# A change to a kernel

A Trainium2 kernel in raw Bass. Each change is traced through the code before it is run; then its result is given, and at the end why.

## The inputs

From the reference program:

~~~python
D_MODEL = 1024
BATCH = 1
SEQ = 512
DEPTH = 2
DEC_BATCH = 8
DEC_SEQ = 4
PAST_LEN = 2048
PAGE_SIZE = 128
N_EVEN = (DEPTH + 1) // 2
N_ODD = DEPTH // 2
WINDOW = 128
ATTN_HEADS = 8
KV_HEADS = 2
HEAD_DIM = 64
ATTN_WIDTH = ATTN_HEADS * HEAD_DIM
KV_WIDTH = KV_HEADS * HEAD_DIM
ROT_DIM = HEAD_DIM // 4
ROPE_THETA = 500000.0
S5_GROUP = 16
S5_WIDTH = D_MODEL // 2
S5_GROUPS = S5_WIDTH // S5_GROUP
S5_STATE = 64
EVEN_IN = ATTN_WIDTH + 2 * KV_WIDTH + S5_WIDTH
EVEN_MIX = ATTN_WIDTH + S5_WIDTH
ML_HEADS = 8
ML_DV = D_MODEL // ML_HEADS
ML_DK = ML_DV // 2
ML_CHUNK = 64
ML_QK = ML_HEADS * ML_DK
ML_WIDTH = ML_HEADS * ML_DV
ODD_IN = 2 * ML_QK + 2 * ML_WIDTH + 2 * ML_HEADS
D_FF = -(-8 * D_MODEL // (3 * 256)) * 256
EPS = 1e-6
kernel_name = 'hybrid_swa_s5_mlstm_step'
~~~

The reference program's inputs, by name, type and shape:

~~~text
x_prompt: float32 [1, 512, 1024]
x_sample: float32 [8, 4, 1024]
cache_k: float32 [1, 8, 128, 2, 64]
cache_v: float32 [1, 8, 128, 2, 64]
state_ssm_re: float32 [1, 8, 32, 64]
state_ssm_im: float32 [1, 8, 32, 64]
state_mlstm_c: float32 [1, 8, 8, 64, 128]
state_mlstm_n: float32 [1, 8, 8, 64]
state_mlstm_m: float32 [1, 8, 8]
norm_mix: float32 [2, 1024]
norm_ffn: float32 [2, 1024]
w_in_even: float32 [1, 1024, 1280]
q_norm: float32 [1, 64]
k_norm: float32 [1, 64]
attn_sinks: float32 [1, 8]
s5_a_re: float32 [1, 32, 64]
s5_a_im: float32 [1, 32, 64]
s5_log_dt: float32 [1, 32, 64]
s5_b_re: float32 [1, 32, 64, 16]
s5_b_im: float32 [1, 32, 64, 16]
s5_c_re: float32 [1, 32, 16, 64]
s5_c_im: float32 [1, 32, 16, 64]
s5_d: float32 [1, 32, 16]
s5_w_glu: float32 [1, 512, 512]
s5_b_glu: float32 [1, 512]
w_out_even: float32 [1, 1024, 1024]
w_in_odd: float32 [1, 1024, 3088]
ml_b_i: float32 [1, 8]
ml_b_f: float32 [1, 8]
ml_out_norm: float32 [1, 1024]
w_out_odd: float32 [1, 1024, 1024]
w_gate: float32 [2, 1024, 2816]
w_up: float32 [2, 1024, 2816]
w_down: float32 [2, 2816, 1024]
~~~

## The kernel

This version passes the check below. Parts that the changes do not touch are left out, as marked.

~~~python
import numpy as np
import concourse.bass as bass
from concourse import mybir
from concourse.alu_op_type import AluOpType as ALU
F32 = mybir.dt.float32
F32R = mybir.dt.float32r
ACT = mybir.ActivationFunctionType
AX = mybir.AxisListType
P = 128
D = 1024
DC = D // P
LP = 512
# ... lines 13 to 20 left out
QG = QH // KVH
# ... lines 22 to 33 left out
NEG = -1e30
# ... lines 35 to 37 left out
def constant_tables():
# ... lines 39 to 49 left out
    half = HD // 8
# ... lines 51 to 79 left out
    st = np.arange(LS)
    same = st[:, None] // NT == st[None, :] // NT
    cs = np.full((P, LS), NEG, f)
    cs[:LS] = np.where(same & (st[:, None] <= st[None, :]), 0, NEG)
    t["sample_causal"] = cs
# ... lines 85 to 113 left out
    def sync(self):
        for name, sem in self.open.items():
            self.eng.wait_ge(sem, self.count[name])
        self.open = {}
# ... lines 118 to 191 left out
def load_panels(K, sp, g, dmas, start=0, end=None):
# ... lines 193 to 207 left out
def split_lo(K, dve, g, s, i):
    dve.wait_ge(K.hi_ready[s], g.n[s] + i + 1)
    dve.tensor_tensor(K.wlo[s][:, 0:g.kc, :], K.wraw[s][:, 0:g.kc, :], K.whi[s][:, 0:g.kc, :].bitcast(F32),
                      ALU.subtract).then_inc(K.lo_ready[s], 1)
# ... lines 212 to 226 left out
        if after is not None and s in after.slots:
# ... lines 228 to 289 left out
def split_x_lo(K, dve, norm, chunks=range(DC)):
    for m in chunks:
        dve.wait_ge(K.sem("x_hi"), DC * norm + m + 1)
        dve.scalar_tensor_tensor(K.xl[:, m, :], K.resid[:, m, :], K.gains[:, norm, m:m + 1],
                                 K.xh[:, m, :].bitcast(F32), ALU.mult, ALU.subtract).then_inc(K.sem("x_lo"), 1)
def wait_x(K, pe, norm):
    return lambda k: pe.wait_ge(K.sem("x_lo"), DC * norm + k + 1)
def cmul(st, eng, s, out_r, out_i, ar, ai, br, bi, tmp):
    st(eng.tensor_tensor(out_r, ar, br, ALU.mult), s)
    st(eng.tensor_tensor(tmp, ai, bi, ALU.mult), s)
    st(eng.tensor_tensor(out_i, ar, bi, ALU.mult), s)
    st.sync()
    st(eng.tensor_tensor(out_r, out_r, tmp, ALU.subtract), s)
    st.sync()
    st(eng.tensor_tensor(tmp, ai, br, ALU.mult), s)
    st.sync()
    st(eng.tensor_tensor(out_i, out_i, tmp, ALU.add), s)
# ... lines 307 to 348 left out
def even_buffers(K):
    nc = K.nc
    B = K.ev = Product()
    r = Region(nc, K.scratch_at)
    area = r.at
    B.yh, B.yl = r("ev_yh", [P, DC, T], F32R), r("ev_yl", [P, DC, T], F32R)
    x = Region(nc, area)
    B.xs = Region(nc, area)("ev_xs", [P, 5, D])
    xi_at = x.at
    x_im = x("s5_x_i", [P, NPAIR, NSUB])
    B.X = [Region(nc, 24576 + 128 + T * 4)("s5_x_r", [P, NPAIR, NSUB]), x_im]
    e_at = x.at
    B.E = [x(f"s5_e_{c}", [P, NPAIR, P]) for c in "ri"]
    late = Region(nc, e_at)
    B.R = [late(f"s5_r_{c}", [P, NPAIR, NSUB]) for c in "ri"]
    B.decay = late("s5_decay", [P, NPAIR, NSUB])
    B.tp = late("s5_tp", [P, NPAIR, NSUB])
    B.rot = [x(f"s5_rot_{c}", [P, NPAIR, NSUB]) for c in "ri"]
    t_at = x.at
    B.f_tmp = x("s5_f_tmp", [P, NPAIR // 2, SUB + 1, S5H])
    B.XS = [x(f"s5_xs_{c}", [P, NPAIR, NB]) for c in "ri"]
# ... lines 370 to 372 left out
    B.kt, B.cos_q = late("s5_kt", [P, NPAIR // 4, P]), late("at_cos_q", [P, T])
    B.c_in = [early(f"s5_c_in_{c}", [P, 4, 2, S5P]) for c in "ri"]
    B.par_in = early("s5_par_in", [P, P])
    B.e_tmp = Region(nc, r.at)("s5_e_tmp", [P, NPAIR, SUB, S5H])
    B.proj = r("ev_proj", [P, NH // 2 + 1, T])
    f_at = r.at
    B.F = [r(f"s5_f_{c}", [P, NPAIR, SUB + 1, S5H]) for c in "ri"]
    g_at = r.at
    B.G = r("s5_g", [P, S5G, P])
    B.eb = [B.G[:, 0:NPAIR, :], B.G[:, NPAIR:2 * NPAIR, :]]
    u_at = r.at
    B.U = r("s5_u", [P, S5G, NB + NSUB + NB])
    early = Region(nc, u_at)
    B.b_in = [early(f"s5_b_in_{c}", [P, NPAIR, S5H]) for c in "ri"]
    B.gn = early("ev_gn", [4 * DC, P])
    h_at = r.at
    B.H = [r(f"s5_h_{c}", [P, NPAIR, NB + 1 + NSUB]) for c in "ri"]
    B.ub = Region(nc, h_at)("s5_ub", [P, 4, SUB * NS])
    early = Region(nc, h_at)
    B.junk, B.diag = early("ev_junk", [P, D]), early("ev_diag", [P, T])
    late = Region(nc, h_at)
    B.bbd = [late(f"s5_bbd_{c}", [P, NPAIR, 2 * S5H]) for c in "ri"]
    assert late.at <= r.at
    B.f_tmp2 = late("s5_f_tmp2", [P, NPAIR // 2, SUB + 1, S5H])
    assert late.at <= r.at
    B.pw = [r(f"s5_pw_{c}", [P, NPAIR, SUB + 1]) for c in "ri"]
    B.bb = [r(f"s5_bb_{c}", [P, NPAIR, S5H]) for c in "ri"]
    B.small, B.par = r("s5_small", [P, 18, NPAIR]), r("s5_par", [P, 3 * NPAIR])
    ct_at = r.at
    B.ct = [r(f"s5_ct_{c}", [P, NPAIR, S5H]) for c in "ri"]
    late = Region(nc, ct_at)
    B.h_nat = [late(f"s5_h_nat_{c}", [P, P]) for c in "ri"]
    B.fin_s = [late(f"s5_fin_s_{c}", [P, NB, NPAIR]) for c in "ri"]
    B.npw = r("s5_npw", [P, NPAIR, SUB + 1])
    B.fin_p, B.t8 = r("s5_fin_p", [P, 2, NPAIR]), r("s5_t8", [P, NPAIR, NB])
    B.d_in, B.b_glu = r("s5_d_in", [P, NPAIR // 4]), r("s5_b_glu_t", [P, 4])
    B.stat = r("ev_stat", [P, 5])
    B.g_qk, B.nsink, B.nsink_s = r("at_g_qk", [P, 2]), r("at_nsink", [P, QH]), r("at_nsink_s", [P, KVH])
    assert r.at <= 229368, r.at
    B.rot_tmp = K.ssum[:].rearrange("p t -> p t")[:, 0:LP].rearrange("p (j k) -> p j k", j=NPAIR)
    B.rot_w = K.sq[:, 0:5 * NPAIR].rearrange("p (x j a) -> p x j a", x=5, a=1)
    late = Region(nc, f_at)
    B.wg = late("s5_wg", [P, 4, 512])
    late = Region(nc, f_at + NPAIR * (SUB + 1) * S5H * 4)
    B.o_glu = [late(f"s5_o{x}", [P, T]) for x in range(2)]
    B.sg = [late(f"s5_sg{x}", [P, T]) for x in range(2)]
    assert late.at <= g_at
    B.up = [Region(nc, g_at + m * 4096)(f"s5_up{m}", [P, T]) for m in range(4)]
    y_at = [area + 4 * T * 4, area + 4 * T * 4 + 4096, area + 12 * T * 4, 24576 + 128 + T * 4]
    B.Y = [Region(nc, y_at[m])(f"s5_y{m}", [NS, SUB, P]) for m in range(4)]
    a = Region(nc, K.xh_at)
    B.kc, B.vc = a("at_kc", [P, NB, P]), a("at_vc", [P, NB, P])
    B.sband_in = Region(nc, a.at)("at_sband_in", [P, NB * WIN + LS])
    B.sband = a("at_sband", [P, NB * WIN + LS], F32R)
    B.qs, B.ptn = a("at_qs", [P, QG, LS]), [a(f"at_ptn{x}", [LS, P]) for x in range(2)]
    B.kc_in = Region(nc, a.at)("at_kc_in", [P, NB, P])
    B.pms = [a(f"at_ps{x}", [P, NB * WIN + LS]) for x in range(2)]
    B.pm = [Region(nc, a.at - 4224)("at_p0", [P, QG, 2 * P]), a("at_p1", [P, QG, 2 * P])]
    B.pts = [Region(nc, a.at + 4096 * x)(f"at_pts{x}", [P, NB, P]) for x in range(2)]
    B.pt = [a(f"at_pt{x}", [P, 2, 512]) for x in range(2)]
    assert a.at <= K.panels_at
    tails = [Region(nc, K.panels_at + n * FH * P * 4 + DC * P * 4) for n in range(6)]
    B.k_nat = [tails[0]("at_k_a", [P, 3, P]), tails[1]("at_k_b", [P, 2, P])]
    B.v_nat = [tails[2]("at_v_a", [P, 3, P]), tails[3]("at_v_b", [P, 2, P])]
    B.mx, B.nm = (tails[1]("at_" + n, [P, UN, QG]) for n in ("mx", "nm"))
    B.dk, B.es = (tails[3]("at_" + n, [P, UN, QG]) for n in ("dk", "es"))
    B.sw = [tails[4](f"at_swap_{n}", [P, P]) for n in "kq"]
    B.den, B.inv = tails[4]("at_den", [P, UN, QG]), tails[4]("at_inv", [P, 44])
    B.band_in = Region(nc, tails[5].at)("at_band_in", [P, 2 * P])
    B.band, B.identr = tails[5]("at_band", [P, 2 * P], F32R), tails[5]("at_identr", [P, P], F32R)
    tails = [Region(nc, K.panels_at + n * FH * P * 4 + DC * P * 4) for n in range(6)]
    B.c_sum, B.p_sum = tails[0]("s5_c_sum", [P, NPAIR, S5H]), tails[2]("s5_p_sum", [P, NPAIR, SUB + 1])
    B.b_dif, B.b_sum = (tails[n](f"s5_b_{m}", [P, NPAIR, S5H]) for n, m in ((1, "dif"), (3, "sum")))
    B.sq = Region(nc, 16512 + -(-K.places["head_back"][0] * 4 // 64) * 64)("at_sq", [P, T])
    B.u_d = nc.dram_tensor("u_scratch", [512, SUB * NS], F32, kind="Internal").ap()
    B.k_d = nc.dram_tensor("kernel_scratch", [S5H, S5G * P], F32, kind="Internal").ap()
def phase_even(K, block):
    nc, I, O, sem, ps, B = K.nc, K.I, K.O, K.sem, K.ps, K.ev
    proj, F, G, U, H, X, XS, E, R, rot, decay = B.proj, B.F, B.G, B.U, B.H, B.X, B.XS, B.E, B.R, B.rot, B.decay
    pw, npw, bb, ct, eb, sm = B.pw, B.npw, B.bb, B.ct, B.eb, small_rows(B.small)
# ... lines 453 to 455 left out
    S = {n: sem("e_" + n) for n in (
        "const", "par_in", "gn_in", "x_in0", "x_in1", "x_in2", "x_in3", "s5_in", "tab", "par_t", "gn_t", "gains", "small", "act", "x_t", "stat", "sln",
        "sinv", "diag", "bc", "rms", "c_t", "ct", "bb", "lam", "powers", "eb", "uz", "et", "e", "u_out", "u_in", "xpe", "xsb", "rot", "f", "f2", "ktp",
        "ktc", "ktd", "k_out", "idd", "zero", "g_in", "h_in", "h_t", "h0", "hz", "r", "scan", "h", "dec", "fin", "fin_t", "fin_sb", "hx",
        "bz", "ype", "ya", "yd", "yt", "up", "wg", "gelu", "glu", "sig", "o", "shi", "slo", "out", "misc",
        "cache", "band", "parts", "sq", "ssq", "ms", "rc", "inv", "swg", "vt", "v", "kct", "kc", "kt", "kn", "kb", "k", "swap", "qc", "cosg", "rs", "rope",
        "qs", "sc", "ns", "nm", "dk", "mx", "ex", "es", "den", "rd", "p", "t", "pa", "pd", "pv", "hi", "lo")}
# ... lines 463 to 482 left out
    def output_factors(half):
        js = slice(half * NPAIR // 2, (half + 1) * NPAIR // 2)
        sh = [P, NPAIR // 2, SUB + 1, S5H]
        return ([F[x][:, js] for x in range(2)],
                [ap[:, js].unsqueeze(2).broadcast_to(sh) for ap in (ct[0], ct[1], B.c_sum)],
                [ap[:, js].unsqueeze(3).broadcast_to(sh) for ap in (pw[0], npw, B.p_sum)])
# ... lines 489 to 494 left out
    def split_lo_of(dve, p):
        s, i = p % 2, p // 2
        dve.wait_ge(K.hi_ready[s], g.n[s] + i + 1)
        dve.tensor_tensor(K.wlo[s][:, 0:DC, :], K.wraw[s][:, 0:DC, :], K.whi[s][:, 0:DC, :].bitcast(F32),
                          ALU.subtract).then_inc(K.lo_ready[s], 1)
# ... lines 500 to 508 left out
        for n in tiles:
            eng.dma_start(B.k_d[:, n * 512:(n + 1) * 512], B.kt[n * S5H:(n + 1) * S5H].rearrange("p a x -> p (a x)"))                .then_inc(S["k_out"], 16)
    def kernel_to_g(eng, subs):
        kd_v = B.k_d.rearrange("h (g x) -> h g x", x=P)
        eng.wait_ge(S["k_out"], 128)
        eng.wait_ge(S["zero"], 2)
        for s in subs:
            row = SUB - 1 - s
            eng.dma_start(G[row * S5H:(row + 1) * S5H, :, s * S5H:P], kd_v[:, :, 0:P - s * S5H]).then_inc(S["g_in"], 16)
    @block.sync
    def _(sp):
        dmas = even_panel_dmas(K)
        def load(p):
            s, i = p % 2, p // 2
            if i:
                sp.wait_ge(K.lo_ready[s], g.n[s] + i)
            for dst, src in dmas(p):
                sp.dma_start(dst, src).then_inc(K.raw_ready[s], 16)
        x_v = I["x_prompt"][0].rearrange("(n p) d -> p n d", p=P)
        def quarter(n):
            sp.dma_start(B.xs[:, 0:4, n * 256:(n + 1) * 256], x_v[:, :, n * 256:(n + 1) * 256]).then_inc(S[f"x_in{n}"], 16)
        quarter(0)
        sp.dma_start(B.xs[0:LS, 4, :], I["x_sample"].rearrange("b t d -> (b t) d")).then_inc(S["x_in0"], 16)
        load(0)
        quarter(1)
        quarter(2)
        load(1)
        quarter(3)
        for x, nm_ in enumerate(("re", "im")):
            sp.dma_start(B.b_in[x][:], I["s5_b_" + nm_][0].rearrange("(j two) p h -> (two p) j h", two=2)).then_inc(S["s5_in"], 16)
            cv = I["s5_c_" + nm_][0].rearrange("g h p -> (g h) p").rearrange("(m q) p -> q m p", q=P)
            for two in range(2):
                sp.dma_start(B.c_in[x][:, :, two, :], cv).then_inc(S["s5_in"], 16)
        skip, last = K.places["head_back"], K.places["band"][0]
        sp.dma_start(K.cst[:, P:skip[0]], I["tables"][:, P:skip[0]]).then_inc(S["tab"], 16)
        sp.dma_start(K.cst[:, skip[1]:last], I["tables"][:, skip[1]:last]).then_inc(S["tab"], 16)
        sp.dma_start(B.band_in[:], K.table_dram("band")).then_inc(S["band"], 16)
        load(2)
        dv = I["s5_d"][0].rearrange("(m a two) h -> m two h a", m=4, two=2)
        for n in range(8):
            sp.dma_start(B.d_in[n * S5H:(n + 1) * S5H, :], dv[n // 2, n % 2], allow_slow_non_contiguous=True).then_inc(S["misc"], 16)
        sp.dma_start(B.b_glu[:], I["s5_b_glu"][0].rearrange("(m p) -> p m", p=P), allow_slow_non_contiguous=True)\
            .then_inc(S["misc"], 16)
        for x, n in enumerate(("q_norm", "k_norm")):
            for two in range(2):
                sp.dma_start(B.g_qk[rows(two), x:x + 1], I[n].rearrange("a d -> d a")).then_inc(S["misc"], 16)
        sp.dma_start(B.nsink[:], I["attn_sinks"][0].partition_broadcast(P)).then_inc(S["misc"], 16)
        sv = I["attn_sinks"].rearrange("a (kv c) -> a c kv", c=QG)
        for c in range(QG):
            sp.dma_start(B.nsink_s[c * LS:(c + 1) * LS, :], sv[0, c].partition_broadcast(LS),
                         allow_slow_non_contiguous=True).then_inc(S["misc"], 16)
        load(3)
        load(4)
        for m in range(4):
            taken(sp, m)
            sp.dma_start(B.u_d[m * P:(m + 1) * P, :], B.ub[:, m, :]).then_inc(S["u_out"], 16)
            if m < 3:
                load(5 + m)
        u_rows(sp, range(0, SUB // 2))
        load(8)
        load(9)
        sp.wait_ge(S["f"], 1)
        sp.wait_ge(S["f2"], 5)
        for x, nm_ in enumerate(("re", "im")):
            sp.dma_start(B.h_nat[x][:], I["state_ssm_" + nm_][0].rearrange("b (j two) p -> (b j) (two p)", two=2))\
                .then_inc(S["h_in"], 16)
        load(10)
        load(11)
        kernel_out(sp, range(0, 8))
        kernel_to_g(sp, range(0, SUB))
        panel_ended(sp, 8)
        panel_ended(sp, 9)
        sp.dma_start(B.kc_in[:], I["cache_k"][0].rearrange("b w h d -> w b (h d)")).then_inc(S["cache"], 16)
        sp.dma_start(B.sband_in[:], K.table_dram("sample_band")).then_inc(S["cache"], 16)
        sp.dma_start(B.vc[:], I["cache_v"][0].rearrange("b w h d -> w b (h d)")).then_inc(S["cache"], 16)
        for o, x in ((9, "cache_k"), (10, "cache_v")):
            sp.dma_start(O[o][0, :, 0:WIN - NT], I[x][0, :, NT:WIN]).then_inc(S["out"], 16)
        sp.wait_ge(S["kn"], 3)
        sp.wait_ge(S["v"], 3)
        sp.dma_start(O[2][0, 0].rearrange("w h d -> w (h d)"), B.k_nat[1][:, 0, :]).then_inc(S["out"], 16)
        sp.dma_start(O[3][0, 0].rearrange("w h d -> w (h d)"), B.v_nat[1][:, 0, :]).then_inc(S["out"], 16)
        sp.wait_ge(S["ype"], 4)
        sp.dma_start(B.wg[:], I["s5_w_glu"][0].rearrange("(k p) n -> p k n", p=P)).then_inc(S["wg"], 16)
        def sample_out(b):
            for o, t in ((9, B.k_nat[1][b * NT:(b + 1) * NT, 1, :]), (10, B.v_nat[1][b * NT:(b + 1) * NT, 1, :])):
                sp.dma_start(O[o][0, b, WIN - NT:WIN].rearrange("w h d -> w (h d)"), t).then_inc(S["out"], 16)
        sp.wait_ge(S["fin_sb"], 3)
        fin_pt = B.t8[0:32].rearrange("p j b -> p (j b)")
        for x in range(2):
            sp.dma_start(O[4 + x][0, 0].rearrange("(j two) p -> j (two p)", two=2), fin_pt[16 * x:16 * x + 16, :]).then_inc(S["out"], 16)
            sp.dma_start(O[11 + x][0].rearrange("b (j two) p -> (b j) (two p)", two=2), B.h_nat[x][:]).then_inc(S["out"], 16)
        for p in range(12, EVEN_PANELS + 2):
            load(p)
            if p < 16:
                sample_out(2 * (p - 12))
                sample_out(2 * (p - 12) + 1)
        sp.wait_ge(S["out"], 16 * 24)
        sp.wait_ge(S["slo"], 4)
        odd_loads(K, sp)
    @block.tensor
    def _(pe):
        def panel(p, k0=0, k1=DC, a=(K.xh, K.xl), before=None, order=range(DC)):
            s, i = p % 2, p // 2
            if k0 == 0:
                pe.wait_ge(K.lo_ready[s], g.n[s] + i + 1)
                if p in (1, 2):
                    pe.wait_ge(sem("resid_prompt"), DC)
                    pe.wait_ge(sem("resid_sample"), DC)
                elif p:
                    taken(pe, {3: 0, 4: 1, EVEN_OUT: EVEN_OUT - 1, EVEN_OUT + 1: EVEN_OUT - 2}.get(p, p - 2))
            b = acc_bank(p)
            for n in range(k0, k1):
                k = order[n]
                if before is not None:
                    before(k)
                for w, x, start, stop in ((K.whi, a[0], n == 0, False), (K.whi, a[1], False, False),
                                          (K.wlo, a[0], False, n == DC - 1)):
                    for h in range(2):
                        ins = pe.matmul(ps[:, b + h, 0:HT], w[s][:, k, :], x[:, k, h * HT:(h + 1) * HT],
                                        start=start, stop=stop)
            if k1 == DC:
                ins.then_inc(K.panel_done[s], 1)
        pe.wait_ge(S["const"], 16)
        pe.wait_ge(S["gn_in"], 64)
# ... lines 633 to 643 left out
        x_chunk(0)
        pe.wait_ge(S["par_in"], 48)
        pe.transpose(ps[:, 0, 0:48], B.par_in[0:48, :], K.cst[0:48, 0:48]).then_inc(S["par_t"], 1)
        x_chunk(1)
        x_chunk(2)
        pe.wait_ge(S["small"], 1)
        pe.wait_ge(S["gains"], 1)
        def then_chunk(k):
            pe.wait_ge(sem("x_lo"), k + 1)
        for k in range(DC):
            panel(0, k, k + 1, before=then_chunk)
            if k + 3 < DC:
                x_chunk(k + 3)
        panel(1, 0, 4)
        pe.wait_ge(S["s5_in"], 96)
        for x in range(2):
            for m in range(4):
                ins = pe.transpose(ps[:, 6 + x, m * P:(m + 1) * P], B.c_in[x][:, m, :, :].rearrange("p a b -> p (a b)"), K.ident)
        ins.then_inc(S["c_t"], 1)
        panel(1, 4)
        panel(2, 0, 6)
        pe.wait_ge(S["diag"], 2)
        pe.wait_ge(S["ct"], 4)
        for n in range(4):
            pe.matmul(ps[:, 6, n * P:(n + 1) * P], K.ones[:], B.diag[:, n * P:(n + 1) * P], start=True, stop=True)
        pe.matmul(ps[:, 7, 0:LS], K.ones[0:LS, :], B.diag[0:LS, LP:T], start=True, stop=True).then_inc(S["bc"], 1)
        panel(2, 6)
        panel(3)
        panel(4, 0, 4)
        def inputs_by_row(k):
            x, b = k // 4, k % 4
            if k == 0:
                pe.wait_ge(S["eb"], 5)
                pe.wait_ge(S["rms"], 2)
                taken(pe, 2)
            if k >= 4:
                pe.wait_ge(S["e"], k - 3)
            for m in range(4):
                ins = pe.transpose(ps[:, 4 + b, m * P:(m + 1) * P], eb[x][:, 4 * b + m, :], K.ident)
            ins.then_inc(S["et"], 1)
        for k in range(4):
            inputs_by_row(k)
        panel(4, 4)
        panel(5, 0, 4)
        for k in range(4, 8):
            inputs_by_row(k)
        panel(5, 4)
        def increments(n):
            x, (j0, j1) = n // 3, PORTIONS[n % 3]
            if n == 0:
                pe.wait_ge(S["u_in"], 16 * SUB)
                pe.wait_ge(S["e"], 8)
            if n >= 2:
                pe.wait_ge(S["xsb"], 2 * (n - 1))
            for j in range(j0, j1):
                for two in range(2):
                    hp = slice(two * S5P, (two + 1) * S5P)
                    ins = pe.matmul(ps[hp, 5 + n % 2, (j - j0) * NS:(j - j0 + 1) * NS], E[x][:, j, hp], U[:, 2 * j + two, NB:NB + NS],
# ... lines 702 to 709 stand in the diff
                for x in range(2):
                    for m in range(4):
                        j = 4 * m + a
                        ins = pe.matmul(ps[m * LS:(m + 1) * LS, 5, a * P:(a + 1) * P], B.bbd[x][:, j, :],
                                        F[x][:, j, 0:SUB, :].rearrange("p a b -> p (a b)"), start=x == 0, stop=x == 1)
            ins.then_inc(S["ktp"], 1)
        def head_sums(n):
            c = NORMED[n]
            pe.wait_ge(S["sq"], n + 1)
            squares = cos if n else B.sq[:]
            for i in range(4):
                pe.matmul(ps[:, 4, 8 * n + 2 * i:8 * n + 2 * i + 2], squares[:, i * P:(i + 1) * P], cols[:, NH - 2:NH], start=True, stop=True)
            at, col = (0, 42) if n == 0 else (c * LS, 40)
            pe.matmul(ps[at:at + LS, 4, col:col + 2], squares[:, LP:T], cols[:, NH - 2:NH], start=True, stop=True).then_inc(S["ssq"], 1)
        def swapped(n):
            c, w = NORMED[n], B.sw[min(n, 1)]
            taken(pe, EVEN_ORDER.index(c))
            pe.matmul(ps[:, 7, :], w[:], proj[:, c, 0:LP], start=True, stop=True)
            pe.matmul(ps[:, 4, swapped_sample(n)], w[:], proj[:, c, LP:T], start=True, stop=True).then_inc(S["swap"], 1)
        def key_rows():
            pe.wait_ge(S["rope"], 1)
            pe.wait_ge(S["ms"], 2)
            for i in range(4):
                pe.transpose(ps[:, 7, i * P:(i + 1) * P], proj[:, 4, i * P:(i + 1) * P], K.ident)
            pe.transpose(ps[0:LS, 4, K_T], proj[:, 4, LP:T], K.ident).then_inc(S["kt"], 1)
        def key_columns():
            pe.wait_ge(S["kn"], 3)
            for i in range(4):
                pe.transpose(ps[:, 7, i * P:(i + 1) * P], nat(B.k_nat, i), K.ident)
            pe.transpose(ps[:, 4, K_B], B.k_nat[1][0:LS, 1, :], K.cst[0:LS, 0:LS]).then_inc(S["kb"], 1)
        def value_rows():
            for i in range(4):
                pe.transpose(ps[:, 7, i * P:(i + 1) * P], proj[:, 5, i * P:(i + 1) * P], K.ident)
            pe.transpose(ps[0:LS, 4, V_T], proj[:, 5, LP:T], K.ident).then_inc(S["vt"], 1)
        panel(6, 0, 2)
        pe.wait_ge(S["e"], 8)
        head_sums(0)
        pe.wait_ge(S["swg"], 2)
        swapped(0)
        panel(6, 2, 4)
        increments(0)
        panel(6, 4, 6)
        increments(1)
        panel(6, 6)
        increments(2)
        panel(7, 0, 2)
        increments(3)
        panel(7, 2, 4)
        increments(4)
        panel(7, 4, 6)
        increments(5)
        panel(7, 6)
        key_rows()
        panel(8, 0, 1)
        kernel_rows()
        panel(8, 1, 2)
        pe.wait_ge(S["kn"], 3)
        head_sums(1)
# ... lines 768 to 812 left out
        def values(u):
            i, hh = units[u]
            pe.wait_ge(S["pa"], u + 1)
            pe.wait_ge(S["pd"], u + 1)
# ... lines 817 to 889 left out
        def sample_transposes(kv):
            u = 8 + kv
            pe.wait_ge(S["p"], u + 1)
            if kv:
                pe.wait_ge(S["pa"], u)
                pe.wait_ge(S["pd"], u)
# ... lines 896 to 901 left out
        def sample_values(kv):
            u = 8 + kv
            pe.wait_ge(S["pa"], u + 1)
            pe.wait_ge(S["pd"], u + 1)
# ... lines 906 to 964 left out
    def _(act):
# ... lines 966 to 1011 left out
            act.activation(v, v, ACT.Exp, scale=-0.5).then_inc(S["sinv"], 1)
        act.wait_ge(S["c_t"], 1)
        for x in range(2):
            cp = ps[:, 6 + x, :].rearrange("p (j two h) -> p j two h", two=2, h=S5H)
            for two in range(2):
                hp = slice(two * S5P, (two + 1) * S5P)
                act.copy(ct[x][hp, :, :], cp[hp, :, two, :]).then_inc(S["ct"], 1)
        split_hi_of(act, 3)
        act.wait_ge(S["bc"], 1)
        act.copy(K.rstd[:, 0:LP], ps[:, 6, :]).then_inc(S["rms"], 1)
        act.copy(K.rstd[:, LP:T], ps[:, 7, 0:LS]).then_inc(S["rms"], 1)
        split_hi_of(act, 4)
        split_hi_of(act, 5)
        def take_inputs(k):
            act.wait_ge(S["et"], k + 1)
            act.copy(E[k // 4][:, 4 * (k % 4):4 * (k % 4) + 4, :].rearrange("p a b -> p (a b)"), ps[:, 4 + k % 4, :])\
                .then_inc(S["e"], 1)
        act.wait_ge(S["diag"], 2)
        for k in range(4):
            take_inputs(k)
        split_hi_of(act, 6)
        for k in range(4, 8):
            take_inputs(k)
        u_rows(act, range(SUB // 2, SUB))
        split_hi_of(act, 7)
        def squared(n):
            c = NORMED[n]
            taken(act, EVEN_ORDER.index(c))
            if n == 1:
                act.wait_ge(S["rope"], 1)
                act.wait_ge(S["cosg"], 2)
            elif n:
                act.wait_ge(S["ssq"], n)
            act.activation(cos if n else B.sq[:], proj[:, c, :], ACT.Square).then_inc(S["sq"], 1)
        def take_increments(n):
            x, (j0, j1) = n // 3, PORTIONS[n % 3]
            act.wait_ge(S["xpe"], n + 1)
            if n == 0:
                act.wait_ge(S["rot"], 1)
            v = ps[:, 5 + n % 2, 0:(j1 - j0) * NS].rearrange("p (j c) -> p j c", c=NS)
            act.copy(X[x][:, j0:j1, :], v[:, :, 0:NSUB]).then_inc(S["xsb"], 1)
            act.copy(XS[x][:, j0:j1, :], v[:, :, NSUB:NS]).then_inc(S["xsb"], 1)
        squared(0)
        take_increments(0)
        act.wait_ge(S["ms"], 2)
        act.wait_ge(S["rc"], 2)
        act.activation(B.inv[:, 0:8], B.inv[:, 0:8], ACT.Sqrt).then_inc(S["inv"], 1)
        act.activation(B.inv[0:LS, 42:44], B.inv[0:LS, 42:44], ACT.Sqrt).then_inc(S["inv"], 1)
        take_increments(1)
        take_increments(2)
        split_hi_of(act, 8)
        act.wait_ge(S["band"], 16)
        act.copy(B.band[:], B.band_in[:]).then_inc(S["parts"], 1)
        act.copy(B.identr[:], K.ident).then_inc(S["parts"], 1)
        for n in range(3, 6):
            take_increments(n)
        act.wait_ge(S["bz"], 2)
        act.wait_ge(S["eb"], 1)
        for x in range(2):
# ... lines 1071 to 1077 stand in the diff
        split_hi_of(act, 9)
        act.wait_ge(S["ktp"], 1)
        act.copy(B.kt[:].rearrange("p a x -> p (a x)"), ps[:, 5, :]).then_inc(S["ktc"], 1)
        squared(2)
        act.wait_ge(S["kb"], 1)
        act.copy(proj[:, 4, 0:LP], ps[:, 7, :]).then_inc(S["k"], 1)
        act.copy(proj[:, 4, LP:T], ps[:, 4, K_B]).then_inc(S["k"], 1)
        act.wait_ge(S["vt"], 1)
        act.copy(B.v_nat[0][:].rearrange("p n x -> p (n x)"), ps[:, 7, 0:3 * P]).then_inc(S["v"], 1)
        act.copy(B.v_nat[1][:, 0, :], ps[:, 7, 3 * P:4 * P]).then_inc(S["v"], 1)
        act.copy(B.v_nat[1][0:LS, 1, :], ps[0:LS, 4, V_T]).then_inc(S["v"], 1)
        act.wait_ge(S["h_t"], 1)
        act.wait_ge(S["ktp"], 1)
        for x in range(2):
            act.copy(H[x][:, :, 0:NB].rearrange("p j b -> p b j"), ps[:, 6, x * P:(x + 1) * P].rearrange("p (b j) -> p b j", b=NB))\
                .then_inc(S["h0"], 1)
        split_hi_of(act, 10)
        squared(3)
        split_hi_of(act, 11)
        squared(4)
        act.wait_ge(S["rc"], 3)
        act.activation(B.inv[:, 8:42], B.inv[:, 8:42], ACT.Sqrt, scale=1.0 / HD).then_inc(S["inv"], 1)
        def exps(u):
            act.wait_ge(S["nm"], u + 1)
            if u < 8:
                i, hh = units[u]
                ks = keys(u)
                if u >= 2:
                    act.wait_ge(S["t"], u - 1)
                for cc in range(2):
                    for kv in range(2):
                        src = ps[:, 2 * ((u + 1) % 2) + kv, :].rearrange("p (c k) -> p c k", c=2)[:, cc, ks]
                        at = 8 + 8 * (2 * hh + cc) + 2 * i + kv
                        ins = act.activation(pm[u % 2][:, 2 * cc + kv, ks], src, ACT.Exp, scale=B.inv[:, at:at + 1],
                                             bias=nm[:, u, 2 * cc + kv:2 * cc + kv + 1], accum_out=den[:, u, 2 * cc + kv:2 * cc + kv + 1])
                ins.then_inc(S["ex"], 1)
                n = QG
            else:
                kv = u - 8
                act.wait_ge(S["t"], 7 + kv)
                for x, (lo, hi) in enumerate(((0, 512), (512, 1024), (1024, 1056))):
                    ins = act.activation(B.pms[kv][:, lo:hi], ps[:, ((0, 1, 2), (3, 5, 6))[kv][x], 0:hi - lo], ACT.Exp,
                                         scale=B.inv[:, 40 + kv:41 + kv], bias=nm[:, u, 0:1], accum_out=den[:, u, x:x + 1])
                ins.then_inc(S["ex"], 1)
                n = 1
            act.wait_ge(S["dk"], u + 1)
            act.activation(es[:, u, 0:n], dk[:, u, 0:n], ACT.Exp).then_inc(S["es"], 1)
        def take_probs(u):
            if u < 8:
                act.wait_ge(S["t"], u + 1)
                ks = slice(0, 512) if units[u][0] else slice(256, 512)
                act.copy(pt[u % 2][:, 0, ks], ps[:, 4, ks]).then_inc(S["pa"], 1)
                return
            kv = u - 8
            act.wait_ge(S["t"], u + 1)
            act.copy(B.ptn[kv][:], ps[0:LS, 2, P:2 * P])
            act.copy(B.pts[kv][:, 0:4, :].rearrange("p b w -> p (b w)"), ps[:, 4, :]).then_inc(S["pa"], 1)
        def high_out(u):
# ... lines 1136 to 1193 left out
    def _(dve):
        st = Steps(dve)
# ... lines 1196 to 1200 left out
        def angles():
# ... lines 1202 to 1207 left out
            st(dve.tensor_scalar(sm("k"), sm("k"), ROUND, None, ALU.subtract), s)
# ... lines 1209 to 1228 left out
        def scales():
# ... lines 1230 to 1246 left out
            st(dve.tensor_tensor(sm("ci"), sm("ci"), sm("t2"), ALU.subtract), s)
# ... lines 1248 to 1302 left out
        st(dve.tensor_tensor(B.b_dif[:], bb[1][:], bb[0][:], ALU.subtract), sb)
# ... lines 1304 to 1308 left out
        se = S["eb"]
        sh = [P, NPAIR, SUB, S5H]
        ev = [eb[x].rearrange("p j (s h) -> p j s h", h=S5H) for x in range(2)]
        pb = [ap[:, :, 0:SUB].unsqueeze(3).broadcast_to(sh) for ap in (pw[0], pw[1], B.p_sum)]
        bv = [ap[:].unsqueeze(2).broadcast_to(sh) for ap in (bb[0], B.b_dif, B.b_sum)]
        dve.wait_ge(S["sinv"], 2)
        dve.wait_ge(S["const"], 16)
        dve.tensor_tensor(B.diag[:, 0:LP].rearrange("p (n c) -> p n c", n=4), K.ident.unsqueeze(1).broadcast_to([P, 4, P]),
                          B.stat[:, 0:4].unsqueeze(2).broadcast_to([P, 4, P]), ALU.mult).then_inc(S["diag"], 1)
        dve.tensor_scalar(B.diag[0:LS, LP:T], K.ident[0:LS, 0:LS], B.stat[0:LS, 4:5], None, ALU.mult).then_inc(S["diag"], 1)
        dve.wait_ge(S["powers"], 1)
        dve.tensor_tensor(ev[0], pb[2], bv[0], ALU.mult).then_inc(se, 1)
        split_lo_of(dve, 3)
        dve.tensor_tensor(ev[1], pb[0], bv[1], ALU.mult).then_inc(se, 1)
        evac(0)
        evac(1)
        dve.wait_ge(se, 2)
        dve.tensor_tensor(ev[1], ev[1], ev[0], ALU.add).then_inc(se, 1)
        split_lo_of(dve, 4)
        dve.tensor_tensor(B.e_tmp[:], pb[1], bv[2], ALU.mult).then_inc(se, 1)
        evac(2)
        dve.wait_ge(se, 4)
        dve.tensor_tensor(ev[0], ev[0], B.e_tmp[:], ALU.subtract).then_inc(se, 1)
        panel_end(3)
        dve.wait_ge(S["tab"], 32)
        dve.wait_ge(S["misc"], 16 * 18)
        for x in range(2):
            dve.tensor_scalar(B.sw[x][:], swap, B.g_qk[:, 1 - x:2 - x], None, ALU.mult).then_inc(S["swg"], 1)
        dve.tensor_scalar(B.nsink[:], B.nsink[:], -1.0, None, ALU.mult).then_inc(S["ns"], 1)
        dve.tensor_scalar(B.nsink_s[:], B.nsink_s[:], -1.0, None, ALU.mult).then_inc(S["ns"], 1)
        dve.tensor_scalar(B.b_glu[:], B.b_glu[:], 0.5, None, ALU.mult).then_inc(S["ns"], 1)
        dve.wait_ge(S["et"], 4)
        dve.memset(G[:, 0:NPAIR, :], 0.0).then_inc(S["zero"], 1)
        panel_end(4)
        dve.wait_ge(S["et"], 8)
        dve.memset(G[:, NPAIR:2 * NPAIR, :], 0.0).then_inc(S["zero"], 1)
        panel_end(5)
        def norm(src, rws, cs, k):
            dve.tensor_scalar(B.inv[rws, cs], src, 1.0 / HD, EPS, ALU.mult, ALU.add).then_inc(S["ms"], 1)
            dve.wait_ge(S["ms"], k)
            dve.reciprocal(B.inv[rws, cs], B.inv[rws, cs]).then_inc(S["rc"], 1)
        def rotated(n):
            dve.wait_ge(S["swap"], n + 1)
            dve.tensor_tensor(B.sq[:, 0:LP], ps[:, 7, :], sin[:, 0:LP], ALU.mult)
            dve.tensor_tensor(B.sq[:, LP:T], ps[:, 4, swapped_sample(n)], sin[:, LP:T], ALU.mult).then_inc(S["rs"], 1)
        def rope(n):
            c = NORMED[n]
            dve.wait_ge(S["sq"], n + 1)
            if n:
                dve.wait_ge(S["cosg"], 2)
                dve.tensor_tensor(proj[:, c, :], proj[:, c, :], B.cos_q[:], ALU.mult).then_inc(S["qc"], 1)
            else:
                dve.scalar_tensor_tensor(proj[:, c, :], proj[:, c, :], B.g_qk[:, 1:2], cos, ALU.mult, ALU.mult).then_inc(S["qc"], 1)
            dve.wait_ge(S["qc"], n + 1)
            dve.wait_ge(S["rs"], n + 1)
            dve.tensor_tensor(proj[:, c, :], proj[:, c, :], B.sq[:], ALU.add).then_inc(S["rope"], 1)
        rotated(0)
        rope(0)
        norm(ps[:, 4, 0:8], slice(0, P), slice(0, 8), 1)
        norm(ps[0:LS, 4, 42:44], slice(0, LS), slice(42, 44), 2)
# ... lines 1369 to 1387 stand in the diff
        dve.tensor_tensor(heads(B.k_nat[0][:].rearrange("p n x -> p (n x)"), 6), heads(ps[:, 7, 0:3 * P], 6),
                          iv[:, 0:6].unsqueeze(2).broadcast_to([P, 6, HD]), ALU.mult).then_inc(S["kn"], 1)
        dve.tensor_tensor(heads(B.k_nat[1][:, 0, :], 2), heads(ps[:, 7, 3 * P:4 * P], 2), iv[:, 6:8].unsqueeze(2).broadcast_to([P, 2, HD]),
                          ALU.mult).then_inc(S["kn"], 1)
        dve.tensor_tensor(heads(B.k_nat[1][0:LS, 1, :], 2), heads(ps[0:LS, 4, K_T], 2),
                          B.inv[0:LS, 42:44].unsqueeze(2).broadcast_to([LS, 2, HD]), ALU.mult).then_inc(S["kn"], 1)
        sr, t = S["r"], B.tp[:]
        dve.wait_ge(S["xsb"], 12)
        dve.wait_ge(S["rot"], 1)
        st(dve.tensor_tensor(R[0][:], X[0][:], rot[0][:], ALU.mult), sr)
        st(dve.tensor_tensor(t, X[1][:], rot[1][:], ALU.mult), sr)
        st(dve.tensor_tensor(R[1][:], X[1][:], rot[0][:], ALU.mult), sr)
        split_lo_of(dve, 9)
        rotated(1)
        rope(1)
        st.sync()
        st(dve.tensor_tensor(R[0][:], R[0][:], t, ALU.add), sr)
        st.sync()
        st(dve.tensor_tensor(t, X[0][:], rot[1][:], ALU.mult), sr)
        id4, idd = B.t8[:, 0:2, :].rearrange("p a b -> p (a b)"), B.t8[:, 2:10, :].rearrange("p (a x) b -> p a (x b)", a=4)
        dve.tensor_reduce(id4, K.ident.rearrange("p (x h) -> p h x", h=S5H), AX.X, ALU.add).then_inc(S["idd"], 1)
        dve.wait_ge(S["idd"], 1)
        dve.tensor_tensor(idd, id4.unsqueeze(1).broadcast_to([P, 4, S5H]), B.d_in[:].unsqueeze(2).broadcast_to([P, 4, S5H]), ALU.mult)\
            .then_inc(S["idd"], 1)
        dve.wait_ge(S["idd"], 2)
        dve.wait_ge(S["ktc"], 1)
        dve.tensor_tensor(B.kt[:, :, 0:S5H], B.kt[:, :, 0:S5H], idd, ALU.add).then_inc(S["ktd"], 1)
        st.sync()
        st(dve.tensor_tensor(R[1][:], R[1][:], t, ALU.subtract), sr)
        st.sync()
        fl = lambda ap: ap.rearrange("p j c -> p (j c)")
        dve.wait_ge(S["dec"], 2)
        rotated(2)
        rope(2)
        evac(8)
        for x in range(2):
            st(dve.tensor_tensor_scan(fl(X[x][:]), fl(decay[:]), fl(R[x][:]), 0.0, ALU.mult, ALU.add), sr)
        st.sync()
        evac(9)
        h = [H[x][:, :, NB + 1:NB + 1 + NSUB] for x in range(2)]
        st(dve.tensor_tensor(R[0][:], X[0][:], rot[0][:], ALU.mult), sr)
        rotated(3)
        rope(3)
        st(dve.tensor_tensor(t, X[1][:], rot[1][:], ALU.mult), sr)
        st(dve.tensor_tensor(R[1][:], X[1][:], rot[0][:], ALU.mult), sr)
        st.sync()
        dve.wait_ge(S["ktp"], 1)
        dve.tensor_tensor(h[0], R[0][:], t, ALU.subtract).then_inc(S["h"], 1)
        rotated(4)
        rope(4)
        dve.wait_ge(S["h"], 1)
        st(dve.tensor_tensor(t, X[0][:], rot[1][:], ALU.mult), sr)
        st(dve.memset(H[0][:, :, NB:NB + 1], 0.0), S["hz"])
        st(dve.memset(H[1][:, :, NB:NB + 1], 0.0), S["hz"])
        dve.wait_ge(S["ssq"], 5)
        norm(ps[:, 4, 8:42], slice(0, P), slice(8, 42), 3)
        st.sync()
        dve.tensor_tensor(h[1], R[1][:], t, ALU.add).then_inc(S["h"], 1)
        def maxima(u):
# ... lines 1447 to 1476 left out
            dve.tensor_tensor(du, nu, ns, ALU.subtract).then_inc(S["dk"], 1)
# ... lines 1478 to 1496 left out
        def take_probs(u):
            dve.wait_ge(S["t"], u + 1)
            if u < 8:
# ... lines 1500 to 1502 left out
                dve.tensor_copy(pt[u % 2][:, 1, ks], ps[:, 7, ks]).then_inc(S["pd"], 1)
            else:
                dve.tensor_copy(B.pts[u - 8][:, 4:8, :].rearrange("p b w -> p (b w)"), ps[:, 7, :]).then_inc(S["pd"], 1)
        def low_out(u):
            dve.wait_ge(S["hi"], u + 1)
            if u < 8:
                i, hh = units[u]
                cs, ts, src = slice(2 * hh, 2 * hh + 2), slice(i * P, (i + 1) * P), ps[:, 4, 0:2 * P].rearrange("p (c t) -> p c t", c=2)
            else:
                cs, ts, src = slice(0, QG), slice(LP, T), ps[:, 2, 0:P].rearrange("p (c t) -> p c t", c=QG)
            dve.tensor_tensor(B.yl[:, cs, ts], src, B.yh[:, cs, ts].bitcast(F32), ALU.subtract).then_inc(S["lo"], 1)
# ... lines 1514 to 1538 left out
        def low_s5(m):
            dve.wait_ge(S["shi"], m + 1)
            dve.scalar_tensor_tensor(perm(B.yl[:, 4 + m, 0:LP], SUB, NSUB), natural(B.o_glu[m % 2], 0, LP, SUB, NSUB), 0.5,
                                     perm(B.yh[:, 4 + m, 0:LP].bitcast(F32), SUB, NSUB), ALU.mult, ALU.subtract)
            dve.scalar_tensor_tensor(perm(B.yl[:, 4 + m, LP:T], NT, NB), natural(B.o_glu[m % 2], LP, T, NT, NB), 0.5,
                                     perm(B.yh[:, 4 + m, LP:T].bitcast(F32), NT, NB), ALU.mult, ALU.subtract).then_inc(S["slo"], 1)
# ... lines 1545 to 1576 left out
                split_lo_of(dve, 6 + u)
        normed(8)
        glu_out(3)
        low_s5(3)
        take_probs(8)
        maxima(9)
        normed(9)
        take_probs(9)
        low_out(8)
        for c in range(DC):
            evac(EVEN_OUT + c)
            if c < DC - 1:
                split_lo_of(dve, EVEN_OUT + c + 2)
            split_wide_lo(K, dve, 1, c)
        split_lo_of(dve, EVEN_PANELS + 1)
    @block.gpsimd
    def _(pool):
        st = Steps(pool)
        s = S["scan"]
        sr = sem("e_pool")
        w = [B.rot_w[:, x] for x in range(2)]
        v = [B.rot_w[:, 2 + x] for x in range(2)]
        tq = B.rot_w[:, 4]
        pool.wait_ge(S["act"], 4)
        st(pool.tensor_copy(w[0], sm("wr").unsqueeze(2)), sr)
        st(pool.tensor_copy(w[1], sm("wi").unsqueeze(2)), sr)
        st.sync()
        for k in range(3):
            cmul(st, pool, sr, *v, *w, *w, tq)
            w, v = v, w
        pool.wait_ge(S["lam"], 2)
        st(pool.memset(pw[0][:, :, 0:1], 1.0), sr)
        st(pool.memset(pw[1][:, :, 0:1], 0.0), sr)
        st(pool.tensor_copy(pw[0][:, :, 1:2], sm("lr").unsqueeze(2)), sr)
        st(pool.tensor_copy(pw[1][:, :, 1:2], sm("li").unsqueeze(2)), sr)
        st.sync()
        for n in (1, 2, 4):
            a = [pw[x][:, :, 1:n + 1] for x in range(2)]
            wb = [pw[x][:, :, n:n + 1].broadcast_to([P, NPAIR, n]) for x in range(2)]
            cmul(st, pool, sr, pw[0][:, :, n + 1:2 * n + 1], pw[1][:, :, n + 1:2 * n + 1], *a, *wb, B.rot_tmp[:, :, 0:n])
        pool.tensor_tensor(B.p_sum[:], pw[0][:], pw[1][:], ALU.add).then_inc(S["powers"], 1)
        st(pool.tensor_tensor(npw[:], pw[0][:], pw[1][:], ALU.subtract), sr)
        st.sync()
        st(pool.memset(rot[0][:, :, 0:1], 1.0), sr)
        st(pool.memset(rot[1][:, :, 0:1], 0.0), sr)
        st(pool.tensor_copy(rot[0][:, :, 1:2], w[0]), sr)
        st(pool.tensor_copy(rot[1][:, :, 1:2], w[1]), sr)
        st.sync()
        n = 1
        while n < NSUB - 1:
            k = min(n, NSUB - 1 - n)
            a = [rot[x][:, :, 1:k + 1] for x in range(2)]
            wb = [rot[x][:, :, n:n + 1].broadcast_to([P, NPAIR, k]) for x in range(2)]
            cmul(st, pool, sr, rot[0][:, :, n + 1:n + 1 + k], rot[1][:, :, n + 1:n + 1 + k], *a, *wb, B.rot_tmp[:, :, 0:k])
            n += k
        pool.memset(K.sq[:, 0:1], 0.0).then_inc(S["rot"], 1)
        pool.wait_ge(S["u_out"], 64)
        for x in range(2):
# ... lines 1635 to 1652 stand in the diff
        pool.wait_ge(S["rope"], 5)
        pool.tensor_copy(B.qs[:], proj[:, 0:QG, LP:T]).then_inc(S["qs"], 1)
        pool.wait_ge(S["fin"], 4)
        pool.wait_ge(S["yt"], 4)
        clear_squares(K, pool, 1)
        for c in range(DC):
            taken(pool, EVEN_OUT + c)
            square_chunk(K, pool, c, c)
LOW = 92
WIDE = HT + LOW
def high_part(t):
    return t[:, 0:2 * WIDE].rearrange("p (a t) -> p a t", a=2)[:, :, 0:HT]
def low_parts(t):
    return t[:, 0:2 * WIDE].rearrange("p (a t) -> p a t", a=2)[:, :, HT:WIDE], t[:, 2 * WIDE:2 * T]
def multiply_wide(K, pe, g, a, before_chunk=None, second=None):
    def body(i):
        for s in g.slots:
            pe.wait_ge(K.lo_ready[s], g.n[s] + i + 1)
            pe.wait_ge(K.acc_free[s], g.n[s] + i)
            for k in range(g.kc):
                if before_chunk is not None and s == g.slots[0] and isinstance(i, int):
                    before_chunk(k)
                if second is not None and s == g.slots[1] and isinstance(i, int) and k == 2:
                    second()
                first, last = k == 0, k == g.kc - 1
                for h in range(2):
                    pe.matmul(K.ps[:, 2 * s + h, 0:WIDE], K.whi[s][:, k, :], a[:, k, h * WIDE:(h + 1) * WIDE], start=first, stop=False)
                pe.matmul(K.ps[:, 4 + s, 0:2 * T - 2 * WIDE], K.whi[s][:, k, :], a[:, k, 2 * WIDE:2 * T], start=first, stop=last)
                for h in range(2):
                    ins = pe.matmul(K.ps[:, 2 * s + h, 0:HT], K.wlo[s][:, k, :], a[:, k, h * WIDE:h * WIDE + HT], start=False, stop=last)
            ins.then_inc(K.panel_done[s], 1)
    peeled = int(before_chunk is not None)
    if peeled:
        body(0)
    loop(pe, peeled, g.pairs, body)
def split_wide_hi(K, act, norm, m):
    act.activation(high_part(K.xx[:, m, :]), halves(K.resid[:, m, :]), ACT.Copy, scale=K.gains[:, norm, m:m + 1])\
        .then_inc(K.sem("x_hi"), 1)
def split_wide_lo(K, dve, norm, m):
    dve.wait_ge(K.sem("x_hi"), DC * norm + m + 1)
    pair, rest = low_parts(K.xx[:, m, :])
    high, x, gain = high_part(K.xx[:, m, :]).bitcast(F32), K.resid[:, m, :], K.gains[:, norm, m:m + 1]
    two = lambda ap: ap[:, 0:2 * LOW].rearrange("p (a t) -> p a t", a=2)
    dve.scalar_tensor_tensor(pair, two(x), gain, two(high[:, 0, :]), ALU.mult, ALU.subtract)
    dve.scalar_tensor_tensor(rest[:, 0:HT - 2 * LOW], x[:, 2 * LOW:HT], gain, high[:, 0, 2 * LOW:HT], ALU.mult, ALU.subtract)
    dve.scalar_tensor_tensor(rest[:, HT - 2 * LOW:], x[:, HT:T], gain, high[:, 1, :], ALU.mult, ALU.subtract)\
        .then_inc(K.sem("x_lo"), 1)
def split_between(K, eng, g, split, evac, late, after, peeled):
    def body(i):
        for s in g.slots:
            evac(s, i)
            split(K, eng, g, s, i + 1)
            late(s, i)
    for i in range(peeled):
        body(i)
    loop(eng, peeled, g.pairs - 1, body)
    for s in g.slots:
        evac(s, g.pairs - 1)
        split(K, eng, after, s, 0)
        late(s, g.pairs - 1)
def phase_ffn(K, block, layer, g_first=None):
# ... lines 1714 to 1727 left out
    for half in range(2):
# ... lines 1729 to 1776 left out
        for half in range(2):
# ... lines 1778 to 1799 left out
        for half in range(2):
# ... lines 1801 to 1815 left out
    def _(dve):
# ... lines 1817 to 1837 left out
        for half in range(2):
# ... lines 1839 to 1859 left out
            def late(s, i):
# ... lines 1861 to 1863 left out
                if s == su:
                    dve.wait_ge(hid_hi, n + i + 1)
                    if wide[half]:
# ... lines 1867 to 1869 left out
                        dve.tensor_tensor(pair, up[:, 0:2 * LOW].rearrange("p (a t) -> p a t", a=2),
                                          high[:, 0, 0:2 * LOW].rearrange("p (a t) -> p a t", a=2), ALU.subtract)
                        dve.tensor_tensor(rest[:, 0:HT - 2 * LOW], up[:, 2 * LOW:HT], high[:, 0, 2 * LOW:HT], ALU.subtract)
                        dve.tensor_tensor(rest[:, HT - 2 * LOW:], up[:, HT:T], high[:, 1, :], ALU.subtract).then_inc(hid_lo, 1)
                    else:
                        dve.tensor_tensor(chunk(hl, i), up[:], chunk(hh, i).bitcast(F32), ALU.subtract).then_inc(hid_lo, 1)
# ... lines 1876 to 1883 left out
        for half in range(2):
# ... lines 1885 to 1962 left out
def odd_buffers(K):
    nc = K.nc
    B = K.ml = Product()
    r = Region(nc, K.scratch_at)
    B.proj = r("projo", [P, 24, T])
    gates_at = r.at
    B.gates = r("gates", [MH, 2, T])
    B.yh = Region(nc, K.scratch_at + 8 * T * 4)("ml_yh", [P, DC, T], F32R)
    B.yl = Region(nc, K.scratch_at + 16 * T * 4)("ml_yl", [P, DC, T], F32R)
    at = {x: r.at + n * T * 4 for n, x in enumerate("elbmrcw")}
    B.e, B.lf, B.cum, B.m, B.rr, B.cc, B.wi = (r(f"ml_g_{x}", [MH, T]) for x in "elbmrcw")
    B.rh = Region(nc, at["e"])("ml_g_rh", [MH, LP], F32R)
    B.rl = Region(nc, at["l"])("ml_g_rl", [MH, LP], F32R)
# ... lines 1976 to 2007 left out
    B.den, B.sqs, B.tmp = (late(f"ml_{x}", [P, MH, LS]) for x in ("den", "sqs", "tmp"))
# ... lines 2009 to 2049 left out
def phase_odd(K, block):
# ... lines 2051 to 2055 left out
    S = {n: sem("ml_" + n) for n in (
# ... lines 2057 to 2059 left out
        "l3", "dcp", "den", "sqs", "msq", "dsqs", "vars", "rss", "tmp", "os", "kscs", "kscm", "dn", "nf", "np", "nt", "nout",
# ... lines 2061 to 2081 left out
    def split_lo_of(dve, p):
        s, i = p % 2, p // 2
        dve.wait_ge(K.hi_ready[s], n0[s] + i + 1)
        dve.tensor_tensor(K.wlo[s][:, 0:DC, :], K.wraw[s][:, 0:DC, :], K.whi[s][:, 0:DC, :].bitcast(F32),
                          ALU.subtract).then_inc(K.lo_ready[s], 1)
# ... lines 2087 to 2124 left out
    def _(pe):
# ... lines 2126 to 2373 left out
        def sample_states(j):
# ... lines 2375 to 2377 left out
            elif j:
                pe.wait_ge(S["tmp"], 1)
# ... lines 2380 to 2524 left out
    def _(dve):
# ... lines 2526 to 2560 left out
        st(dve.scalar_tensor_tensor(lf[:], f, 0.0, e[:], ALU.min, ALU.subtract), s)
# ... lines 2562 to 2571 left out
        st(dve.tensor_tensor(rr[:], cum[:], m[:], ALU.subtract), s)
        st(dve.tensor_tensor(cc[:], ig, cum[:], ALU.subtract), s)
# ... lines 2574 to 2581 left out
        dve.tensor_tensor(B.rl[:], rr[:, 0:LP], B.rh[:].bitcast(F32), ALU.subtract).then_inc(S["parts"], 1)
# ... lines 2583 to 2707 left out
        dve.tensor_tensor(flat(B.tmp), ps[:, 6, 0:2 * P], flat(B.ems), ALU.mult).then_inc(S["tmp"], 1)
        dve.wait_ge(S["tmp"], 1)
        gv = B.gain[:].rearrange("p (j two) -> p two j", two=2)
        vs = by_parity(proj[:, 8:16, :], LP, T)
        for two in range(2):
            dve.tensor_tensor(vs[:, two], B.tmp[:, 4 * two:4 * two + 4, :], gv[:, two, :].unsqueeze(2).broadcast_to([P, 4, LS]),
# ... lines 2714 to 2720 left out
        def out_lo(h):
            dve.wait_ge(S["yhi"], h + 1)
            dve.tensor_tensor(B.yl[:, h, :], proj[:, 16 + h, :], B.yh[:, h, :].bitcast(F32), ALU.subtract).then_inc(S["ylo"], 1)
# ... lines 2724 to 2798 left out
~~~

## The check

Each version is built for the chip and then run in the instruction-level simulator with its race detector on. The run must end, and the outputs must be finite and agree with the reference within bounds. A version can fail by a data race, a semaphore race, a deadlock, NaN or inf, wrong values, a read of memory that it has not written, or a refusal by the build. The simulator fills memory that was never written with NaN and refuses most reads of bytes that still belong to an earlier tile.

## Change 1, to the kernel above

~~~diff
--- before.py
+++ after.py
@@ -702,8 +702,7 @@
                                     start=True, stop=True)
             ins.then_inc(S["xpe"], 1)
         def kernel_rows():
-            pe.wait_ge(S["f"], 1)
-            pe.wait_ge(S["f2"], 5)
+            pe.wait_ge(S["f2"], 10)
             pe.wait_ge(S["hx"], 4)
             pe.wait_ge(S["xsb"], 12)
             for a in range(4):
@@ -1071,7 +1070,7 @@
             for two in range(2):
                 hp = slice(two * S5P, (two + 1) * S5P)
                 act.copy(B.bbd[x][hp, :, two * S5H:(two + 1) * S5H], bb[x][hp]).then_inc(S["hx"], 1)
-        act.wait_ge(S["f"], 1)
+        act.wait_ge(S["f2"], 5)
         act.wait_ge(S["misc"], 16 * 18)
         act.activation(B.cos_q[:], cos, ACT.Copy, scale=B.g_qk[:, 0:1]).then_inc(S["cosg"], 1)
         squared(1)
@@ -1369,19 +1368,25 @@
         dve.wait_ge(S["u_out"], 64)
         dve.wait_ge(S["ct"], 4)
         dve.wait_ge(S["cosg"], 1)
-        f, (ca, cb, cs), (p0, pd, ps_) = output_factors(1)
         sf = S["f2"]
-        dve.tensor_tensor(f[0], cs, p0, ALU.mult).then_inc(sf, 1)
-        dve.tensor_tensor(f[1], ca, pd, ALU.mult).then_inc(sf, 1)
-        dve.tensor_tensor(B.f_tmp2[:], cb, ps_, ALU.mult).then_inc(sf, 1)
+        def output_products(half, tmp):
+            f, (ca, cb, cs), (p0, pd, ps_) = output_factors(half)
+            dve.tensor_tensor(f[0], cs, p0, ALU.mult).then_inc(sf, 1)
+            dve.tensor_tensor(f[1], ca, pd, ALU.mult).then_inc(sf, 1)
+            dve.tensor_tensor(tmp[:], cb, ps_, ALU.mult).then_inc(sf, 1)
+        def output_sums(half, tmp):
+            f = output_factors(half)[0]
+            dve.wait_ge(sf, 5 * half + 3)
+            dve.tensor_tensor(f[1], f[1], f[0], ALU.subtract).then_inc(sf, 1)
+            dve.wait_ge(sf, 5 * half + 4)
+            dve.tensor_tensor(f[0], f[0], tmp[:], ALU.subtract).then_inc(sf, 1)
+        output_products(0, B.f_tmp)
+        output_sums(0, B.f_tmp)
+        output_products(1, B.f_tmp2)
         panel_end(6)
-        dve.wait_ge(sf, 3)
-        dve.tensor_tensor(f[1], f[1], f[0], ALU.subtract).then_inc(sf, 1)
-        dve.wait_ge(sf, 4)
-        dve.tensor_tensor(f[0], f[0], B.f_tmp2[:], ALU.subtract).then_inc(sf, 1)
+        output_sums(1, B.f_tmp2)
         evac(7)
         dve.wait_ge(S["kt"], 1)
-        dve.wait_ge(S["f"], 1)
         dve.wait_ge(S["inv"], 2)
         heads = lambda ap, n: ap.rearrange("p (n d) -> p n d", d=HD)
         iv = B.inv[:, 0:8]
@@ -1635,18 +1640,7 @@
             pool.memset(B.bbd[x][:], 0.0).then_inc(S["bz"], 1)
         pool.wait_ge(S["ct"], 4)
         pool.tensor_tensor(B.c_sum[:], ct[0][:], ct[1][:], ALU.add).then_inc(S["cosg"], 1)
-        pool.wait_ge(S["eb"], 5)
-        pool.wait_ge(S["cosg"], 1)
         st.open = {}
-        pool.wait_ge(S["powers"], 1)
-        f, (ca, cb, cs), (p0, pd, ps_) = output_factors(0)
-        st(pool.tensor_tensor(f[0], cs, p0, ALU.mult), sr)
-        st(pool.tensor_tensor(f[1], ca, pd, ALU.mult), sr)
-        st(pool.tensor_tensor(B.f_tmp[:], cb, ps_, ALU.mult), sr)
-        st.sync()
-        st(pool.tensor_tensor(f[1], f[1], f[0], ALU.subtract), sr)
-        st.sync()
-        pool.tensor_tensor(f[0], f[0], B.f_tmp[:], ALU.subtract).then_inc(S["f"], 1)
         pool.wait_ge(S["xpe"], 6)
         pool.memset(decay[:, :, 0:1], 0.0).then_inc(S["dec"], 1)
         pool.tensor_copy(decay[:, :, 1:NSUB], sm("m8").unsqueeze(2).broadcast_to([P, NPAIR, NSUB - 1])).then_inc(S["dec"], 1)
~~~

### Trace

1. The diff, hunk by hunk.
 - PE `kernel_rows`: the waits `f`>=1 and `f2`>=5 become `f2`>=10.
 - ACT, before `B.cos_q` is written: `f`>=1 becomes `f2`>=5.
 - DVE: the products and sums of half 0 now run here into `F[x][:, 0:NPAIR/2]` with `B.f_tmp`, followed by half 1 with `B.f_tmp2`. The wait on `f` before the key rows is gone.
 - Pool: the half 0 computation goes, with its waits `eb`>=5, `cosg`>=1 and `powers`>=1, and with `.then_inc(S["f"], 1)`.

2. DVE count of `f2`. `output_products(0, ...)` gives 1, 2, 3. `output_sums(0, ...)` waits for 5*0+3 = 3, the subtract gives 4, it waits for 4, and the next gives 5. `output_products(1, ...)` gives 6, 7, 8. `output_sums(1, ...)` waits for 8, gives 9, waits for 9, and gives 10. Each wait is met by DVE instructions issued before it. Each wait threshold equals the sum of all increments issued so far, so completion of every earlier product is implied. The arithmetic closes.

3. Are the removed Pool waits replaced for half 0?
 - `cosg`>=1: DVE has `dve.wait_ge(S["cosg"], 1)` ahead of the block, and `c_sum` carries that increment.
 - `powers`>=1: DVE waited for it earlier, before `ev[0]`, which covers `p_sum` and `pw`.
 - `npw`: Pool writes it after `powers`, then runs `st.sync()`, and `cosg` is incremented later on that queue. DVE's `cosg` wait therefore orders `npw` as well.
 - `eb`>=5: DVE's own last `ev[0]` subtract. PE waits for `eb`>=5 before the `et` transposes, and DVE waited for `et`>=4 and `et`>=8 before the memsets of `G`, so it is complete.
 No operand of half 0 is left unordered.

4. `B.f_tmp` is now written by DVE. Its place is `x("s5_f_tmp", ...)`, after `rot`, inside the area that `B.xs` covered. `c_in` and `par_in` come from an `early` region whose base stands in left-out lines 370 to 372. If they share the bytes, the reader of `c_in` is the PE transpose group ending in `c_t`. ACT waits for `c_t` and increments `ct`, and DVE waits for `ct`>=4. `par_in` was transposed earlier on PE, before that group, and PE matmuls complete in program order. The old contents are finished with. The exact overlap is not printed.

5. `B.cos_q` and `B.kt` come from a `late` region and may cover `f_tmp`. ACT writes `cos_q` after `f2`>=5. The fifth increment belongs to the subtract that reads `f_tmp` last, so completion of the reader is established. `kt` follows `ktp`, for which PE first waits for `f2`>=10. Closed by `act.wait_ge(S["f2"], 5)`.

6. `cosg` has two incrementers, Pool for the first and ACT for the second. ACT's increment comes after `f2`>=5, and DVE issues that only after `cosg`>=1. Pool's is therefore always first, and the DVE wait for 1 cannot be met by ACT's.

7. Is there a cycle between DVE and ACT here? ACT waits for `hx` work, `bz`, `misc` and `f2`>=5. DVE reaches 5 with `u_out` 64, `ct` and `cosg`, none of which ACT provides after that point (`ct` was earlier). Likewise PE's `f2`>=10 in `kernel_rows` needs DVE to pass `panel_end(6)`, and panel 6 is issued by PE before `kernel_rows`. Neither forms a cycle.

8. Who still waits for `S["f"]`? The diff drops the waits of PE, ACT and DVE. The SP block, though, prints
 `load(9)`
 `sp.wait_ge(S["f"], 1)`
 `sp.wait_ge(S["f2"], 5)`
 and no hunk touches it: the first hunk begins at line 702 on both sides, so nothing earlier was altered. The wait stays in the new version.

9. Who increments `S["f"]`? The only printed increment was Pool's `pool.tensor_tensor(f[0], f[0], B.f_tmp[:], ALU.subtract).then_inc(S["f"], 1)`, which the last hunk removes. The new DVE code increments `sf = S["f2"]` only. Could a left-out line increment it? The name stood for "half 0 of F is complete" with threshold 1 at four waiters. A second increment elsewhere would have let those waits pass on something else, and the passing version would not have been free of a semaphore race. `e_f` is also distinct from `e_f2`, since names are formed as `"e_" + n`. On the printed lines it remains 0.

10. Consequence on SP. The queue issues loads 0 to 9, the `u_d` stores and its share of `u_rows`, then stops for good at `f`>=1. Never issued are the `h_nat` loads (`h_in`), `load(10)`, `load(11)`, `kernel_out` on SP, `kernel_to_g`, the cache loads, `wg`, and all panels from 12. DVE's and ACT's splits of panel 10 need `raw_ready`, which does not come, and PE cannot run panel 10. The Trainium skill lists an unsatisfiable semaphore wait among the usual causes of a hang.

11. A secondary point: SP's `f2`>=5 used to mean half 1 complete and now would mean only half 0 complete. The `h_nat` load lies over `ct`, which half 1 still reads, so a race would be open there. It lies behind the wait that never passes, so it is not reached.

12. Ranking: the missing increment stops SP on every schedule, and no earlier race turned up in the moved DVE code. The forecast is a hang at `sp.wait_ge(S["f"], 1)`, with the early `h_nat` overwrite masked behind it.

Verdict before the run: it deadlocks (chance of passing: 3 in 100).

### Result

The version deadlocked.

~~~text
DeadlockException: Deadlock detected!
simulate(): machine quiescent with 45 timeline(s) still parked — deadlock:
  core 0 I-1186: parked on SemWait { wait: SyncWait { sync_type: semaphore, id: 154, ant_name: Some("e_h_in"), wait_mode: sem_ge_imm, wait_value: Some(32), wait_reg: None }, receive_overhead_ns: 29 }
  core 0 I-1203: parked on DeviceAc
~~~

## Trying a fix

Steps 8 to 10 found it: I-1186 waits for `e_h_in`>=32, the two `h_nat` loads behind SP's wait on `f`; I-1203's line is cut. Step 11's `f2`>=5 needs mending too. Only `f2`>=10 covers both halves' reads of `ct` before `h_nat` overwrites it.

~~~diff
--- before.py
+++ after.py
@@ -568,6 +568,5 @@
         load(8)
         load(9)
-        sp.wait_ge(S["f"], 1)
-        sp.wait_ge(S["f2"], 5)
+        sp.wait_ge(S["f2"], 10)
         for x, nm_ in enumerate(("re", "im")):
             sp.dma_start(B.h_nat[x][:], I["state_ssm_" + nm_][0].rearrange("b (j two) p -> (b j) (two p)", two=2))\
~~~

DVE makes exactly ten `f2` increments, the last after every product that reads `ct`, so the `h_nat` loads now start and overwrite nothing still needed. Reaching ten needs `panel_end(6)`; SP has issued panels up to 9 by then, so no cycle shows. The remaining risk is a left-out wait on `f` or `f2`, or a race over `f_tmp`'s bytes now that DVE writes them. Both look unlikely. Chance of passing: 88 in 100.

The patched version passed the check.

The pass bears out that dropping SP's wait on `f` ends the hang; with `f2`>=10 in its place no race was reported at the `h_nat` loads. The patched version was not run on a chip. It cures the fault and keeps the change whole: SP waits for both halves, as it did before. The try's "Only `f2`>=10" is false. The reads of `ct` in half 1 are products, which give counts 6 to 8, and the two subtracts that give 9 and 10 do not read `ct`. So `f2`>=8 already covers those reads, and 10 waits for the finished half 1. No other printed wait needs mending.

## Why change 1 failed

The deciding rule comes from the code: a wait needs an increment that some queue still issues, and its count must include the stage it stands for. Before the change, Pool's increment of `f` and DVE's five of `f2` together told SP that both halves were finished. A chip would hang as well, since the Trainium skill's page on debugging hangs names unsatisfiable semaphore waits as a usual cause.

The trace in hindsight. The forecast was right; steps 8 and 9 decided it.

One statement in step 4 is false: `B.f_tmp` does not lie inside the area of `B.xs`. `B.xs` takes 5 x 1024 x 4 = 20480 bytes from `area`. With `NPAIR` = 16 and `NSUB` = 64, `x_im` (4096) and the two `B.E` tiles (2 x 8192) fill exactly those bytes, and `B.rot` and `B.f_tmp` come after them. The forecast does not depend on it. Step 7 counts the `hx` work among ACT's waits, but ACT makes the `hx` increments itself; the conclusion of the step holds. The `f2` counts in step 2 recount to 3, 4, 5, 8, 9 and 10.

Steps 4 and 5 rest on left-out region bases for `c_in`, `kt` and `cos_q`. Step 9 infers that no left-out line increments `f`; the result supports this. Its reason is too strong: a second increment ordered after Pool's, or after the waits, would have been no semaphore race in the passing version. The race of step 11 was masked by the hang and not run. The patched version does not have it, because it waits for 10. Its pass also agrees with the conclusions of steps 3 to 7.

To carry over. When work moves to another engine and its semaphore is dropped, search every queue, DMA queues included, for waits on the old name. Where the surviving semaphore now counts more stages, recompute each threshold from the stage it must cover, as with PE's wait in `kernel_rows`, which reads both halves of `F` and so goes from `f2`>=5 to `f2`>=10.
